# Expert row selection moved from an indirect DMA gather to one-hot matmuls on resident activations, with the expert output tile moved into the shared scratch

A Trainium2 kernel in raw Bass, reviewed for correctness before it was run.

## The reference

~~~python
import jax, jax.numpy as jnp
from jax import lax
import numpy as np
D_MODEL = 1024
BATCH = 1
SEQ = 256
DEPTH = 2
CHUNK = 64
N_EVEN = (DEPTH + 1) // 2
N_ODD = DEPTH // 2
EPS = 1e-6
NEG_INF = -1e30
HEAD_DIM = 64
A_HEADS = 8
A_KV_HEADS = 2
A_GROUP = A_HEADS // A_KV_HEADS
A_WINDOW = 128
A_WIN_CHUNKS = A_WINDOW // CHUNK
B_HEADS = 8
B_LEFT_CHUNKS = 8
B_MAX_REL = 256
A_Q_W = A_HEADS * HEAD_DIM
A_KV_W = A_KV_HEADS * HEAD_DIM
B_W = B_HEADS * HEAD_DIM
IN_W = A_Q_W + 2 * A_KV_W + 3 * B_W
IN_SPLITS = [A_Q_W, A_Q_W + A_KV_W, A_Q_W + 2 * A_KV_W, A_Q_W + 2 * A_KV_W + B_W, A_Q_W + 2 * A_KV_W + 2 * B_W]
MIX_W = A_Q_W + B_W
C_HEADS = 16
C_Q_LORA = 384
C_KV_LORA = 256
C_NOPE = 64
C_ROPE = 32
C_QK = C_NOPE + C_ROPE
C_V = 64
ROPE_THETA = 10000.0
Q_BLOCK = 128
D_FF = 2816
N_EXPERTS = 8
TOP_K = 2
EXPERT_FF = 3584
kernel_name = "hybrid_chunk_causal_swa_u2_mla_moe"
def rms_norm(x, g):
    xf = x.astype(jnp.float32)
    y = xf * lax.rsqrt(jnp.mean(xf * xf, axis=-1, keepdims=True) + EPS)
    return (y * g.astype(jnp.float32)).astype(x.dtype)
def swiglu(h, w_gate, w_up, w_down):
    return (jax.nn.silu(h @ w_gate) * (h @ w_up)) @ w_down
def alibi_slopes(n):
    return jnp.asarray(2.0 ** (-8.0 * np.arange(1, n + 1) / n), dtype=jnp.float32)
def band_indices(n_chunks, back):
    band = (back + 1) * CHUNK
    idx = jnp.arange(n_chunks)[:, None] * CHUNK - back * CHUNK + jnp.arange(band)[None, :]
    return jnp.maximum(idx, 0), idx >= 0
def mixer_a(q, k, v, q_gain, k_gain, sinks):
    b, s = q.shape[:2]
    nc = s // CHUNK
    band = A_WIN_CHUNKS * CHUNK
    q = rms_norm(q, q_gain)
    k = rms_norm(k, k_gain)
    idx, valid = band_indices(nc, A_WIN_CHUNKS - 1)
    kb = jnp.take(k, idx, axis=1)
    vb = jnp.take(v, idx, axis=1)
    qc = q.reshape(b, nc, CHUNK, A_KV_HEADS, A_GROUP, HEAD_DIM)
    sc = jnp.einsum("bcikgd,bcjkd->bckgij", qc, kb).astype(jnp.float32) * (HEAD_DIM ** -0.5)
    dist = jnp.abs(jnp.arange(CHUNK)[:, None] - jnp.arange(band)[None, :] + (band - CHUNK)).astype(jnp.float32)
    slopes = alibi_slopes(A_HEADS).reshape(A_KV_HEADS, A_GROUP)
    sc = sc - slopes[:, :, None, None] * dist
    sc = jnp.where(valid[None, :, None, None, None, :], sc, NEG_INF)
    sink = sinks.astype(jnp.float32).reshape(A_KV_HEADS, A_GROUP)[:, :, None, None]
    m = jnp.maximum(jnp.max(sc, axis=-1, keepdims=True), sink)
    p = jnp.exp(sc - m)
    p = (p / (jnp.sum(p, axis=-1, keepdims=True) + jnp.exp(sink - m))).astype(v.dtype)
    o = jnp.einsum("bckgij,bcjkd->bcikgd", p, vb)
    return o.reshape(b, s, A_HEADS * HEAD_DIM)
def mixer_b(q, k, v, q_gain, k_gain, rel_bias):
    b, s = q.shape[:2]
    nc = s // CHUNK
    band = (B_LEFT_CHUNKS + 1) * CHUNK
    q = rms_norm(q, q_gain)
    k = rms_norm(k, k_gain)
    idx, valid = band_indices(nc, B_LEFT_CHUNKS)
    kb = jnp.take(k, idx, axis=1)
    vb = jnp.take(v, idx, axis=1)
    qc = q.reshape(b, nc, CHUNK, B_HEADS, HEAD_DIM)
    sc = jnp.einsum("bcihd,bcjhd->bchij", qc, kb).astype(jnp.float32) * (HEAD_DIM ** -0.5)
    rel = jnp.arange(CHUNK)[:, None] - jnp.arange(band)[None, :] + (band - CHUNK)
    rel = jnp.clip(rel, -B_MAX_REL, B_MAX_REL) + B_MAX_REL
    sc = sc + rel_bias.astype(jnp.float32)[:, rel]
    sc = jnp.where(valid[None, :, None, None, :], sc, NEG_INF)
    p = jax.nn.softmax(sc, axis=-1).astype(v.dtype)
    o = jnp.einsum("bchij,bcjhd->bcihd", p, vb)
    return o.reshape(b, s, B_HEADS * HEAD_DIM)
def rope_tables(s):
    pos = jnp.arange(s, dtype=jnp.float32)
    inv_freq = 1.0 / (ROPE_THETA ** (jnp.arange(0, C_ROPE, 2, dtype=jnp.float32) / C_ROPE))
    ang = pos[:, None] * inv_freq[None, :]
    ang = jnp.concatenate([ang, ang], axis=-1)
    return jnp.cos(ang), jnp.sin(ang)
def apply_rope(x, cos, sin):
    half = x.shape[-1] // 2
    rot = jnp.concatenate([-x[..., half:], x[..., :half]], axis=-1)
    return (x.astype(jnp.float32) * cos[None, :, None, :] + rot.astype(jnp.float32) * sin[None, :, None, :]).astype(x.dtype)
def mixer_c(h, w_dq, q_a_gain, w_uq, w_dkv, kv_a_gain, w_ukv, q_gain, k_gain, w_o):
    b, s, _ = h.shape
    cq = rms_norm(h @ w_dq, q_a_gain)
    q = (cq @ w_uq).reshape(b, s, C_HEADS, C_QK)
    ckv_kr = h @ w_dkv
    ckv = rms_norm(ckv_kr[..., :C_KV_LORA], kv_a_gain)
    k_rope = ckv_kr[..., C_KV_LORA:]
    kv = (ckv @ w_ukv).reshape(b, s, C_HEADS, C_NOPE + C_V)
    k_nope, v = kv[..., :C_NOPE], kv[..., C_NOPE:]
    k = jnp.concatenate([k_nope, jnp.broadcast_to(k_rope[:, :, None, :], (b, s, C_HEADS, C_ROPE))], axis=-1)
    q = rms_norm(q, q_gain)
    k = rms_norm(k, k_gain)
    cos, sin = rope_tables(s)
    q = jnp.concatenate([q[..., :C_NOPE], apply_rope(q[..., C_NOPE:], cos, sin)], axis=-1)
    k = jnp.concatenate([k[..., :C_NOPE], apply_rope(k[..., C_NOPE:], cos, sin)], axis=-1)
    nb = s // Q_BLOCK
    q_blocks = q.reshape(b, nb, Q_BLOCK, C_HEADS, C_QK).transpose(1, 0, 2, 3, 4)
    key_chunk = jnp.arange(s) // CHUNK
    scale = C_QK ** -0.5
    def block(args):
        qb, blk = args
        sc = jnp.einsum("bqhd,bkhd->bhqk", qb, k).astype(jnp.float32) * scale
        q_chunk = (blk * Q_BLOCK + jnp.arange(Q_BLOCK)) // CHUNK
        mask = key_chunk[None, :] <= q_chunk[:, None]
        sc = jnp.where(mask[None, None], sc, NEG_INF)
        p = jax.nn.softmax(sc, axis=-1).astype(v.dtype)
        return jnp.einsum("bhqk,bkhd->bqhd", p, v)
    o = lax.map(block, (q_blocks, jnp.arange(nb)))
    o = o.transpose(1, 0, 2, 3, 4).reshape(b, s, C_HEADS * C_V)
    return o @ w_o
def moe_swiglu(h, router, e_gate, e_up, e_down):
    b, s, d = h.shape
    xt = h.reshape(b * s, d)
    logits = (xt @ router).astype(jnp.float32)
    top_vals, top_idx = lax.top_k(logits, TOP_K)
    w = jax.nn.softmax(top_vals, axis=-1)
    gates = jnp.einsum("nk,nke->ne", w, jax.nn.one_hot(top_idx, N_EXPERTS, dtype=jnp.float32)).astype(h.dtype)
    out = jnp.zeros_like(xt)
    for e in range(N_EXPERTS):
        out = out + gates[:, e:e + 1] * swiglu(xt, e_gate[e], e_up[e], e_down[e])
    return out.reshape(b, s, d)
def setup_inputs(seed: int = 0) -> dict:
    key = jax.random.key(seed)
    ks = iter(jax.random.split(key, 32))
    def w(shape, fan_in):
        return jax.random.normal(next(ks), shape, jnp.float32) * (fan_in ** -0.5)
    def gain(shape):
        return 1.0 + 0.02 * jax.random.normal(next(ks), shape, jnp.float32)
    return {
        "x": jax.random.normal(next(ks), (BATCH, SEQ, D_MODEL), jnp.float32),
        "ev_attn_norm": gain((N_EVEN, D_MODEL)),
        "ev_w_in": w((N_EVEN, D_MODEL, IN_W), D_MODEL),
        "ev_a_q_norm": gain((N_EVEN, HEAD_DIM)),
        "ev_a_k_norm": gain((N_EVEN, HEAD_DIM)),
        "ev_a_sinks": 0.5 * jax.random.normal(next(ks), (N_EVEN, A_HEADS), jnp.float32),
        "ev_b_q_norm": gain((N_EVEN, HEAD_DIM)),
        "ev_b_k_norm": gain((N_EVEN, HEAD_DIM)),
        "ev_b_rel_bias": 0.1 * jax.random.normal(next(ks), (N_EVEN, B_HEADS, 2 * B_MAX_REL + 1), jnp.float32),
        "ev_w_out": w((N_EVEN, MIX_W, D_MODEL), MIX_W),
        "ev_ffn_norm": gain((N_EVEN, D_MODEL)),
        "ev_w_gate": w((N_EVEN, D_MODEL, D_FF), D_MODEL),
        "ev_w_up": w((N_EVEN, D_MODEL, D_FF), D_MODEL),
        "ev_w_down": w((N_EVEN, D_FF, D_MODEL), D_FF),
        "od_attn_norm": gain((N_ODD, D_MODEL)),
        "od_w_dq": w((N_ODD, D_MODEL, C_Q_LORA), D_MODEL),
        "od_q_a_norm": gain((N_ODD, C_Q_LORA)),
        "od_w_uq": w((N_ODD, C_Q_LORA, C_HEADS * C_QK), C_Q_LORA),
        "od_w_dkv": w((N_ODD, D_MODEL, C_KV_LORA + C_ROPE), D_MODEL),
        "od_kv_a_norm": gain((N_ODD, C_KV_LORA)),
        "od_w_ukv": w((N_ODD, C_KV_LORA, C_HEADS * (C_NOPE + C_V)), C_KV_LORA),
        "od_q_norm": gain((N_ODD, C_QK)),
        "od_k_norm": gain((N_ODD, C_QK)),
        "od_w_o": w((N_ODD, C_HEADS * C_V, D_MODEL), C_HEADS * C_V),
        "od_ffn_norm": gain((N_ODD, D_MODEL)),
        "od_router": w((N_ODD, D_MODEL, N_EXPERTS), D_MODEL),
        "od_e_gate": w((N_ODD, N_EXPERTS, D_MODEL, EXPERT_FF), D_MODEL),
        "od_e_up": w((N_ODD, N_EXPERTS, D_MODEL, EXPERT_FF), D_MODEL),
        "od_e_down": w((N_ODD, N_EXPERTS, EXPERT_FF, D_MODEL), EXPERT_FF),
    }
def reference(x, ev_attn_norm, ev_w_in, ev_a_q_norm, ev_a_k_norm, ev_a_sinks, ev_b_q_norm, ev_b_k_norm,
              ev_b_rel_bias, ev_w_out, ev_ffn_norm, ev_w_gate, ev_w_up, ev_w_down,
              od_attn_norm, od_w_dq, od_q_a_norm, od_w_uq, od_w_dkv, od_kv_a_norm, od_w_ukv,
              od_q_norm, od_k_norm, od_w_o, od_ffn_norm, od_router, od_e_gate, od_e_up, od_e_down):
    b, s, _ = x.shape
    for layer in range(DEPTH):
        i = layer // 2
        if layer % 2 == 0:
            h = rms_norm(x, ev_attn_norm[i])
            proj = h @ ev_w_in[i]
            a_q, a_k, a_v, b_q, b_k, b_v = jnp.split(proj, IN_SPLITS, axis=-1)
            out_a = mixer_a(a_q.reshape(b, s, A_HEADS, HEAD_DIM),
                            a_k.reshape(b, s, A_KV_HEADS, HEAD_DIM),
                            a_v.reshape(b, s, A_KV_HEADS, HEAD_DIM),
                            ev_a_q_norm[i], ev_a_k_norm[i], ev_a_sinks[i])
            out_b = mixer_b(b_q.reshape(b, s, B_HEADS, HEAD_DIM),
                            b_k.reshape(b, s, B_HEADS, HEAD_DIM),
                            b_v.reshape(b, s, B_HEADS, HEAD_DIM),
                            ev_b_q_norm[i], ev_b_k_norm[i], ev_b_rel_bias[i])
            x = x + jnp.concatenate([out_a, out_b], axis=-1) @ ev_w_out[i]
            h = rms_norm(x, ev_ffn_norm[i])
            x = x + swiglu(h, ev_w_gate[i], ev_w_up[i], ev_w_down[i])
        else:
            h = rms_norm(x, od_attn_norm[i])
            x = x + mixer_c(h, od_w_dq[i], od_q_a_norm[i], od_w_uq[i], od_w_dkv[i], od_kv_a_norm[i],
                            od_w_ukv[i], od_q_norm[i], od_k_norm[i], od_w_o[i])
            h = rms_norm(x, od_ffn_norm[i])
            x = x + moe_swiglu(h, od_router[i], od_e_gate[i], od_e_up[i], od_e_down[i])
    return x
_drawn_inputs = setup_inputs
def setup_inputs(seed=0):
    import zlib
    import numpy as np
    out = dict(_drawn_inputs(seed))
    spreads = {}
    factors = {'ev_attn_norm': 4.529,
     'ev_a_k_norm': 3.171,
     'ev_a_sinks': 5.145,
     'ev_b_q_norm': 7.709,
     'ev_b_k_norm': 3.019,
     'od_q_a_norm': 4.307,
     'od_kv_a_norm': 8.0,
     'od_q_norm': 4.085,
     'od_k_norm': 4.319,
     'od_ffn_norm': 8.0}
    for name, (base, spread) in spreads.items():
        noise = np.random.default_rng([zlib.crc32(name.encode()), seed]).standard_normal(out[name].shape)
        drawn = base * np.exp(spread * noise) if base else spread * noise
        out[name] = __import__('jax').numpy.asarray(drawn.astype(out[name].dtype))
    for name, factor in factors.items():
        out[name] = (out[name] * factor).astype(out[name].dtype)
    return out
~~~

## The kernel before

This version passed the check below.

Parts that the change does not touch are left out, as marked.

~~~python
from contextlib import ExitStack
import numpy as np
import concourse.bass as bass
from concourse import mybir
ALU = mybir.AluOpType
ACT = mybir.ActivationFunctionType
AX = mybir.AxisListType
F32 = mybir.dt.float32
F32R = mybir.dt.float32r
I32 = mybir.dt.int32
U32 = mybir.dt.uint32
P = 128
D = 1024
KD = D // P
SEQ = 256
TB = SEQ // P
CHUNK = 64
EPS = 1e-6
NEG = -1e30
LEAST = -3e38
HD = 64
A_HEADS, A_KV, B_HEADS = 8, 2, 8
IN_W = 2304
MAX_REL = 256
C_HEADS, C_NOPE, C_ROPE, C_V = 16, 64, 32, 64
C_QK = C_NOPE + C_ROPE
Q_LORA, KV_LORA = 384, 256
D_FF = 2816
N_EXP = 8
E_FF = 3584
CAP = 128
CAP_N = 64
OVER = 3
PAIRS = N_EXP // 2
SLOTS = 2 * (PAIRS + OVER)
OVER_AT = SLOTS + 1
NW = 512
RING = 7
PIECE = KD * NW
SPLITS = 4
QUARTER = PIECE // 4
LEAD = SPLITS
E_PLACES = 7 * (0, 1, 2, 3, 4) + (0, 1, 2, 3) + 9 * (0, 1, 2, 3, 4)
AHEAD = 4
HEADS0 = A_HEADS + B_HEADS
HEADS = HEADS0 + C_HEADS
KBUFS = 4
LANES = 128 + 256
E_RING = 8
E_PIECE = RING * PIECE // E_RING
E_KIND = 8
E_PIECES = 3 * E_KIND
E_UNITS = E_PIECE // NW
HALF_K = 14
G_BANK = (4, 5, 0, 1, 2, 3, 6)
U_BANK = (7, 4, 5, 0, 1, 2, 3)
D_BANK = (4, 5)
T_BANK = (6, 7)
N_BLOCKS = ((0, 512), (512, 512), (1024, 512), (1536, 256))
N_TURNS = ((0, 4), (4, 4), (8, 4), (12, 2))
N_T_BANK = (0, 2)
N_D_BANK = 6
PLAIN = 2
NOBODY = 4.0 * SEQ
Q_GROUPS = ((0, 5), (5, 10), (10, 16))
ORDER0 = (0, 5, 4, 1, 2, 7, 6, 3, 8, 9, 10, 11, 12, 13, 14, 15)
TILE0 = (0, 1, 0, 1, 2, 3, 2, 3, 4, 4, 5, 5, 6, 6, 7, 7)
TURN_STEP = {3: (2, 3), 7: (4,), 9: (5,), 11: (6,), 13: (7,)}
STEPS0 = HEADS0 + 5
IN_COLS = ((0, NW), (NW, NW), (2 * NW, NW), (3 * NW, NW // 2), (3 * NW + NW // 2, NW))
IN_FIRST = 16
SLOT = {0: (16,), 1: (17,), 3: (18,), 5: (19,),
        9: (20,), 11: (21,), 13: (22,), 15: (23,), 17: (24,), 19: (25,), 20: (26, 27)}
O_ORDER = ((0, 0), (0, 2), (0, 4), (1, 0), (0, 6), (1, 2), (1, 4), (1, 6))
O_AFTER = 2
O_TILES = {9: (0,), 12: (1,), 15: (2,), 16: (3,), 17: (4,), 18: (5,), 19: (6,), 20: (7,)}
O_SPLIT = {3: 1, 5: 2, 8: 3, 12: 4, 16: 5, 18: 6, 19: 7, 20: 8}
ROW_ORDER = {("out", 0): (0, 2, 1, 3)}
A_Q, A_K, A_V, B_Q, B_K, B_V = 0, 512, 640, 768, 1280, 1792
C_ID, C_TRI, C_IOTA, C_DIST, C_MASK, C_ROT = 0, 128, 256, 384, 768, 1152
C_TOK = C_ROT + TB * 2 * C_ROPE
C_ALL = C_TOK + TB
G_FWD = {0: 0, 1: KD, 2: 2 * KD, 3: 3 * KD}
G_QA = 4 * KD
G_KVA = G_QA + Q_LORA // P
G_AQ = G_KVA + KV_LORA // P
G_AK, G_BQ, G_BK, G_CQ, G_CK = (G_AQ + i for i in range(1, 6))
G_ALL = G_CK + 1
# ... lines 89 to 120 left out
def plan(w):
    pieces, quarters = [], []
    def add(stage, src, nk, n, place, kind="", c=0):
# ... lines 124 to 127 left out
        pieces.append(dict(stage=stage, src=src, nk=nk, n=n, place=place, kind=kind, c=c, per=per,
                           q0=first, q1=len(quarters)))
    def cols(ap, c0, n):
        return ap[0, :, c0:c0 + n].rearrange("(k p) n -> p k n", p=P)
    for j, (c0, n) in enumerate(IN_COLS):
# ... lines 133 to 169 left out
E_ORDER = quarter_order()
# ... lines 171 to 189 left out
def trunk(nc, a, out):
# ... lines 191 to 195 left out
    NQ = len(quarters)
    EQ = E_PIECES * E_UNITS // 2
# ... lines 198 to 203 left out
    with ExitStack() as ctx:
        def sb(name, shape, dt=F32):
            return ctx.enter_context(nc.sbuf_tensor(name, shape, dt))
        def sem(name):
            return ctx.enter_context(nc.semaphore(name))
# ... lines 209 to 239 left out
        NORM = 66
# ... lines 241 to 276 left out
        bank = [ctx.enter_context(nc.psum_tensor(f"bank{i}", [P, NW], F32)) for i in range(8)]
# ... lines 278 to 409 left out
        LAST_CHUNK = (D_FF - 1) // NW
# ... lines 411 to 431 left out
        idx_t = sb("idx_t", [P, 3], U32)
        idx_next, idx_cur, zero_u = (idx_t[:, i:i + 1] for i in range(3))
        gates = sb("gates", [P, 7])
        lower = gates[:, 6:7]
        next_pair, cur_pair = gates[:, 0:2], gates[:, 2:4]
        gate_cur, rinv_cur, seen_rows, seen_y = (gates[:, i:i + 1] for i in range(2, 6))
        oh = act_t
        e_hi_at = [w_hi[:, p, :].rearrange("p (a n) -> p a n", a=8) for p in range(SPLITS)]
        e_hi_at += [hT_hi[:, :, CAP:2 * CAP]]
        e_lo_at = [w_lo[:, p, :].rearrange("p (a n) -> p a n", a=8) for p in range(SPLITS)]
        e_lo_at += [hT_lo[:, :, CAP:2 * CAP]]
        eT_hi = aT_hi[:, :, :].rearrange("p a n -> p (a n)")
        eT_lo = aT_lo[:, :, :].rearrange("p a n -> p (a n)")
        he = h[:, 0, :]
        ye = h[:, 1, :]
        ye_act = flat[:, 0:E_FF]
        n_act = flat[:, 0:E_FF // 2]
        n_actT = flat[:, E_FF // 2:E_FF]
        n_rowsT = flat[:, E_FF:E_FF + NW].rearrange("p (a n) -> p a n", a=4)
        ring_flat = ring[:, :, :].rearrange("p a b -> p (a b)")
        key, rank, narrow_by = (cnt[:, i, :] for i in (4, 5, 6))
        higher = kr[:, :, :].rearrange("p t n -> p (t n)").rearrange("p (e f) -> p e f", e=N_EXP)
        chosen = kr[:, :, :].rearrange("p t n -> p (t n)").rearrange("p (a b e) -> p a b e", a=PAIRS, b=2)
        spread = ones[:, :].rearrange("p (t j e) -> p t j e", t=TB, j=N_EXP)
        h_rows = nc.dram_tensor("h_rows", (SEQ, D), F32, kind="Internal").ap()
        h_halves = h_rows.rearrange("s (b d) -> (s b) d", b=2)
        out_halves = out[0].rearrange("s (b d) -> (s b) d", b=2)
        router = y[:, 0:KD * N_EXP]
        logitsT = y[0:N_EXP, NW:NW + SEQ]
        logits_done = sem("logits_done")
        logits_copied = sem("logits_copied")
        spare_ready = sem("spare_ready")
        mask_ready = sem("mask_ready")
        counted = sem("counted")
        route_ready = sem("route_ready")
# ... lines 467 to 476 left out
        e_once = sem("e_once")
        n_rows = sem("n_rows")
        n_used = sem("n_used")
        n_silu = sem("n_silu")
        n_block = sem("n_block")
        n_hidden = sem("n_hidden")
        n_turned = sem("n_turned")
        n_actT_ready = sem("n_actT_ready")
        sorted_ready = sem("sorted_ready")
        h_stored = sem("h_stored")
        x_stored = sem("x_stored")
        placed = sem("placed")
        idx_ready = sem("idx_ready")
        idx_taken = sem("idx_taken")
        gate_taken = sem("gate_taken")
        gathered = sem("gathered")
        rows_turned = sem("rows_turned")
        y_ready = sem("y_ready")
        scattered = sem("scattered")
        FACTOR = {"in": (NORM, rinv_ready, 1), "dq": (NORM, rinv_ready, 3), "dkv": (NORM, rinv_ready, 3),
                  "uq": (2, lat_rinv, 1), "ukv": (64, lat_rinv, 2)}
        HEAD_SUMS0 = 5
        SPLIT_FIRST = {1: "ffn", 2: "dq"}
        ROW_ENDS = [pieces[stage_pieces(s)[-1]]["q1"] - 1 for s in ("out", "ffn")]
        X_ADDS = {0: 0, 1: 4, 2: 8, 3: 12}
        TURNS = 16 * E_PIECES // E_RING
# ... lines 503 to 518 left out
        def _(sp):
            def load_rows(which):
                if which == "bias":
                    for dst, keys in ((bias0, P), (bias1, 2 * P)):
                        src = bass.AP(a["ev_b_rel_bias"].tensor, MAX_REL + 1 - P,
                                      [[1, P], [2 * MAX_REL + 1, B_HEADS], [1, keys]])
                        sp.dma_start(dst, src).then_inc(braw_loaded, 16)
# ... lines 526 to 612 left out
        def experts_pe(pe, three, turn_norm):
# ... lines 614 to 624 left out
            for t in range(TB):
                pe.wait_ge(x_added, X_ADDS[3] - TB + t + 1)
                for k in range(KD // 2, KD):
                    mm = pe.transpose(late_bank(k)[:, t * P:(t + 1) * P], xres[:, t, k * P:(k + 1) * P], ident)
                    if t == TB - 1:
                        mm.then_inc(hT_turned, 1)
# ... lines 631 to 635 left out
            for t in range(TB):
                mm = pe.transpose(bank[4][:, SEQ + t * N_EXP:SEQ + (t + 1) * N_EXP],
                                  logitsT[:, t * P:(t + 1) * P], ident[0:N_EXP, 0:N_EXP])
            mm.then_inc(logits_done, 1)
            idle_matmuls(9)
            pe.wait_ge(mask_ready, 1)
            mask = lambda t: route[:, 0, t * N_EXP:(t + 1) * N_EXP]
            tri = cst[:, C_TRI:C_TRI + P]
            pe.matmul(bank[5][:, 0:8], tri, mask(0), start=True, stop=True)
            pe.matmul(bank[5][:, 8:16], ones[:, :], mask(0), start=True, stop=False)
            pe.matmul(bank[5][:, 8:16], tri, mask(1), start=False, stop=True)
            pe.matmul(bank[5][:, 16:24], ones[:, :], mask(0), start=True, stop=False)
            pe.matmul(bank[5][:, 16:24], ones[:, :], mask(1), start=False, stop=True).then_inc(counted, 1)
            idle_matmuls(6)
            def first_rows():
                pe.wait_ge(h_ready, 2)
                pe.wait_ge(first_hot, 1)
                for k in range(KD):
                    for t in range(TB):
                        mm = pe.matmul(bank[1 + k // 4 * 2][:, (k % 4) * P:(k % 4 + 1) * P],
                                       h[:, t, k * P:(k + 1) * P], oh[:, t, 0:CAP], start=(t == 0), stop=(t == 1))
                    if k % 4 == 3:
                        mm.then_inc(rows_turned, 1)
            def place():
                for t in range(TB):
                    mm = pe.matmul(bank[7][:, 0:3], oh[:, t, 0:CAP], pick_t[:, t, :], start=(t == 0), stop=(t == 1))
                mm.then_inc(placed, 1)
            def turn_rows():
                for k in range(KD):
                    mm = pe.transpose(bank[1 + k // 4 * 2][:, (k % 4) * P:(k % 4 + 1) * P],
                                      he[:, k * P:(k + 1) * P], ident)
                    if k % 4 == 3:
                        mm.then_inc(rows_turned, 1)
            def out(b):
                return bank[b][:, :].rearrange("p (a n) -> p a n", a=4)
            def quarter(s, n):
                pe.wait_ge(lo_ready, upto(s, EQ, NQ + n + 1))
                for m, u in enumerate(units_at(n)):
                    wh, wl = (at[place_of(n)][:, 4 * m:4 * m + 4, :] for at in (e_hi_at, e_lo_at))
                    kind, k, b = unit_of(u)
                    if kind == "down":
                        half = slice(k % 8 * P, (k % 8 + 1) * P)
# ... lines 678 to 682 left out
            def wide(s):
                def turn(g):
                    pe.wait_ge(e_hidden, upto(s, E_UNITS, 4 if g < 3 else E_UNITS))
                    for b in range(4):
                        half, r = divmod(4 * g + b, HALF_K)
                        at = half * HALF_K * P
                        mm = pe.transpose(bank[T_BANK[g % 2]][:, b * P:(b + 1) * P],
                                          ye_act[:, at + r:at + HALF_K * P:HALF_K], ident)
                    mm.then_inc(e_turned, 1)
                up0 = E_KIND * E_UNITS // 2
                down0 = 2 * up0
                for n in range(EQ):
# ... lines 695 to 698 left out
                    if n == up0:
                        pe.wait_ge(idx_ready, upto(s, 2, 2))
                    if up0 <= n < up0 + 4:
                        pe.wait_ge(e_silu, upto(s, E_UNITS, min(2 * (n - up0) + 1, E_UNITS - 1)))
# ... lines 703 to 708 left out
                    if n >= down0 and (n - down0) % 4 == 1 and n + 4 < EQ:
                        turn((n - down0) // 4 + 1)
                    if n == 1 and opening(s):
                        pe.wait_ge(slot_ready, 1)
                        place()
                    if n == 21:
                        pe.wait_ge(slot_ready, upto(s, 2, 2))
                        place()
                    if n == 72:
                        pe.wait_ge(gathered, upto(s, 32, 16))
                        for b in range(4):
                            mm = pe.transpose(bank[0][:, b * P:(b + 1) * P], he[:, b * P:(b + 1) * P], ident)
                        mm.then_inc(rows_turned, 2)
            def narrow(s):
                def turn(g):
                    pe.wait_ge(n_hidden, upto(s, 4, 2 if g == 0 else 4))
                    first, tiles = N_TURNS[g]
                    for b in range(tiles):
                        half, r = divmod(first + b, HALF_K // 2)
                        at = half * HALF_K * P // 2
                        mm = pe.transpose(bank[N_T_BANK[g % 2]][:, b * P:(b + 1) * P],
                                          n_act[:, at + r:at + HALF_K * P // 2:HALF_K // 2], ident)
                    mm.then_inc(n_turned, 1)
                def both(dst, n, left, rights, first, final):
                    for g in range(2):
                        mm = pe.matmul(dst[g * CAP_N:(g + 1) * CAP_N, 0:n], left, rights[g], start=first, stop=final)
                    return mm
                def here(i):
                    pe.wait_ge(e_arrived[i % E_RING], upto(s, 2 * TURNS, TURNS + piece_arrived(i)))
                pe.wait_ge(n_rows, upto(s, 1, 1))
                for i in range(2 * E_KIND):
                    up, k = divmod(i, E_KIND)
                    here(i)
                    if i == E_KIND:
                        pe.wait_ge(y_ready, upto(s, 2, 1))
                        pe.wait_ge(idx_ready, upto(s, 2, 3))
                    w = e_ring(i).rearrange("p (m g) -> p g m", g=2)
                    left = n_rowsT[:, k % 4, k // 4 * CAP_N:(k // 4 + 1) * CAP_N]
                    for b, (at, n) in enumerate(N_BLOCKS):
                        mm = both(bank[4 * up + b], n, left, [w[:, g, at:at + n] for g in range(2)], k == 0, k == KD - 1)
# ... lines 749 to 756 left out
                for k in range(2 * HALF_K):
# ... lines 758 to 760 left out
                    if k % 8 == 0:
                        pe.wait_ge(n_actT_ready, upto(s, 4, k // 8 + 1))
                    left = n_actT[:, k // 2 * P + k % 2 * CAP_N:k // 2 * P + (k % 2 + 1) * CAP_N]
                    at = k * D
                    mm = both(bank[N_D_BANK], NW, left, [ring_flat[:, at + g * NW:at + (g + 1) * NW] for g in range(2)],
                              k == 0, k == 2 * HALF_K - 1)
                    if any((E_UNITS * (j + 1) - 1) // 2 == k for j in range(E_KIND)):
                        mm.then_inc(n_used, 1)
                    if k % 8 == 2 and k + 8 < 2 * HALF_K + 4:
                        turn(k // 8 + 1)
                    if k == 20:
                        pe.wait_ge(gathered, upto(s, 32, 32))
                        turn_rows()
            first_rows()
            wide((None, 0))
            pe.wait_ge(route_ready, 1)
            over = pe.value_load(ids[0:1, OVER_AT:OVER_AT + 1], min_val=0, max_val=OVER)
            last = over + (PAIRS - 1)
            for pair in range(PLAIN):
                narrow((None, pair))
                wide((None, pair + 1))
            with pe.Fori(0, over + (PAIRS - 1 - PLAIN)) as u:
                narrow((u, PLAIN))
# ... lines 784 to 786 left out
        def _(pe):
            normed = {stage_pieces(s)[0]: n for n, s in enumerate(("in", "ffn", "dq"))}
            def three(dst, hi, lo, whi, wlo, first, final):
                pe.matmul(dst, hi, whi, start=first, stop=False)
                pe.matmul(dst, lo, whi, start=False, stop=False)
                return pe.matmul(dst, hi, wlo, start=False, stop=final)
            def product(q, dst, s_hi, s_lo, ks=None):
                n, k0, kn = quarters[q]
# ... lines 795 to 811 left out
            def flags(p, k):
                if p["kind"] == "rows":
                    return k == 0 and p["c"] == 0, k == p["nk"] - 1 and p["c"] == 1
                if p["kind"] != "down":
# ... lines 816 to 822 left out
            def turn_norm(n, banks=range(4)):
                for b in banks:
# ... lines 825 to 828 left out
                    for kk in range(2):
                        for t in range(TB):
                            k = 2 * b + kk
                            at = kk * SEQ + t * P
                            mm = pe.transpose(norm_bank(n, b)[:, at:at + P], xres[:, t, k * P:(k + 1) * P], ident)
                    mm.then_inc(hT_turned, 1)
            def turn_latents(ks, src, of):
# ... lines 836 to 1032 left out
            pe.wait_ge(gains_loaded, 16)
            pe.transpose(bank[7][:, 0:G_ALL], g_rows, ident[0:G_ALL, 0:G_ALL]).then_inc(gains_turned, 1)
            idle_matmuls(3)
            turn_norm(0, (0, 1))
# ... lines 1037 to 1057 left out
            experts_pe(pe, three, turn_norm)
        def eights(ap):
            return ap.rearrange("p (a n) -> p a n", a=8)
        def experts_act(act, link):
            act.wait_ge(gain_row_loaded, 32)
# ... lines 1063 to 1071 left out
            def high(k):
# ... lines 1073 to 1075 left out
                act.activation(hT_hi[:, k, :], src, ACT.Copy,
                               scale=g_cols[:, G_FWD[3] + k:G_FWD[3] + k + 1]).then_inc(hT_hi_ready, 1)
            def first_split(q):
                if new_piece(q):
# ... lines 1080 to 1092 left out
                high(k)
            link(half_squares(1, NORM))
            for t in range(TB):
                o = act.activation(rt[:, NORM + t:NORM + t + 1], ss[:, NORM + t:NORM + t + 1], ACT.Sqrt,
                                   bias=ss[:, 2 + t:3 + t], scale=1.0 / D)
            o.then_inc(norm_sqrt, 1)
            act.activation(rt[:, 0:1], eps[:, 0:1], ACT.Exp)
            for q in range(AHEAD - 2, AHEAD):
                first_split(q)
            act.wait_ge(h_ready, 2)
            act.dma_start(h_rows.rearrange("(t p) d -> p t d", p=P), h[:, :, :]).then_inc(h_stored, 16)
            act.wait_ge(mask_ready, 1)
            act.wait_ge(rinv_ready, 4)
            for t in range(TB):
                o = act.activation(route[:, 13, t:t + 1], route[:, 12, t:t + 1], ACT.Exp,
                                   scale=rinv[:, NORM + t:NORM + t + 1])
            o.then_inc(e_once, 1)
            def take_gathered(first):
                for m in range(2):
                    act.wait_ge(rows_turned, first + m)
                    act.activation(hT_hi[:, 4 * m:4 * m + 4, 0:CAP],
                                   bank[1 + 2 * m][:, :].rearrange("p (a n) -> p a n", a=4), ACT.Copy)\
# ... lines 1115 to 1117 left out
            def split(s, n):
# ... lines 1119 to 1122 left out
                act.activation(e_hi_at[place_of(n)], eights(e_quarter(n)), ACT.Copy).then_inc(hi_ready, 1)
            def next_pair_taken(s, slot):
                act.wait_ge(y_ready, upto(s, 2, slot + 1))
                act.wait_ge(idx_ready, upto(s, 2, slot + 2))
                act.activation(cur_pair, next_pair, ACT.Copy).then_inc(gate_taken, 1)
            def wide(s):
# ... lines 1129 to 1133 left out
                for n in range(EQ):
                    if n + AHEAD < EQ:
                        split(s, n + AHEAD)
                    if n == 4 and opening(s):
                        act.wait_ge(idx_ready, 1)
                        act.activation(cur_pair, next_pair, ACT.Copy).then_inc(gate_taken, 1)
                    ended = ended_banks("gate", n)
                    if ended:
                        act.wait_ge(quarter_used, upto(s, EQ, NQ + n + 1))
                        act.wait_ge(x_stored, 16)
                    for b in ended:
                        act.activation(ye_act[:, b * NW:(b + 1) * NW], bank[G_BANK[b]][:, :], ACT.Silu, scale=rinv_cur)\
                           .then_inc(e_silu, 1)
                    if n == down0 - 2:
                        turned(0)
                    if n >= down0 and (n - down0) % 4 == 1 and n + 4 < EQ:
                        turned((n - down0) // 4 + 1)
                    if n == 73:
                        act.wait_ge(rows_turned, upto(s, 4, 4))
                        act.activation(n_rowsT, bank[0][:, :].rearrange("p (a n) -> p a n", a=4), ACT.Copy)\
                           .then_inc(n_rows, 1)
                act.wait_ge(quarter_used, upto(s, EQ, NQ + EQ))
                act.wait_ge(gate_taken, upto(s, 2, 1))
                act.wait_ge(idx_taken, upto(s, 2, 1))
                for half in range(2):
                    o = act.activation(ye[:, half * NW:(half + 1) * NW], bank[D_BANK[half]][:, :], ACT.Copy,
                                       scale=gate_cur)
                o.then_inc(y_ready, 1)
                next_pair_taken(s, 0)
            def narrow(s, after):
                act.wait_ge(gate_taken, upto(s, 2, 2))
                for b, (at, n) in enumerate(N_BLOCKS):
                    if b < 3:
                        act.wait_ge(n_block, upto(s, 6, b + 1))
                    else:
                        act.wait_ge(n_used, upto(s, E_PIECES, E_KIND))
                    act.activation(n_act[:, at:at + n], bank[b][:, 0:n], ACT.Silu, scale=rinv_cur).then_inc(n_silu, 1)
                for g, (first, tiles) in enumerate(N_TURNS):
                    act.wait_ge(n_turned, upto(s, 4, g + 1))
                    act.activation(n_actT[:, first * P:(first + tiles) * P], bank[N_T_BANK[g % 2]][:, 0:tiles * P],
                                   ACT.Copy).then_inc(n_actT_ready, 1)
# ... lines 1175 to 1179 left out
                act.wait_ge(gate_taken, upto(s, 2, 2))
                act.wait_ge(idx_taken, upto(s, 2, 2))
                act.activation(ye[:, 0:NW], bank[N_D_BANK][:, :], ACT.Copy, scale=gate_cur).then_inc(y_ready, 1)
                next_pair_taken(s, 1)
                if after:
# ... lines 1185 to 1198 left out
        def _(act):
# ... lines 1200 to 1237 left out
            def norm(n):
# ... lines 1239 to 1243 left out
                for k in range(KD):
# ... lines 1245 to 1252 left out
                    act.activation(hT_hi[:, k, :], bank[k // 2][:, (k % 2) * SEQ:(k % 2 + 1) * SEQ], ACT.Copy,
                                   scale=g_cols[:, G_FWD[n] + k:G_FWD[n] + k + 1]).then_inc(hT_hi_ready, 1)
                if n in SPLIT_FIRST:
                    split_to(pieces[stage_pieces(SPLIT_FIRST[n])[0]]["q0"] + LEAD)
# ... lines 1257 to 1298 left out
            def heads0():
                act.wait_ge(rows_loaded, 48)
                for i in range(STEPS0):
# ... lines 1302 to 1326 left out
                    if i in TURN_STEP:
# ... lines 1328 to 1332 left out
                        else:
                            act.activation(qT0[:, u % 2, :], bank[0][:, 0:SEQ], ACT.Copy,
                                           scale=g_cols[:, G_BQ:G_BQ + 1])
                            act.activation(kT_of(u), bank[0][:, SEQ:2 * SEQ], ACT.Copy,
                                           scale=g_cols[:, G_BK:G_BK + 1]).then_inc(qkT_ready, 2)
                    n = i - 5
                    if 0 <= n < HEADS0 and n % 2:
# ... lines 1340 to 1533 left out
        def experts_dve(dve, projection, split_to, link):
            R = lambda i: route[:, i, :].rearrange("p (t e) -> p t e", e=N_EXP)
# ... lines 1536 to 1546 left out
            def gained(half):
                at = slice(half * NW, (half + 1) * NW)
                for t in range(TB):
                    o = dve.tensor_tensor(h[:, t, at], xres[:, t, at], acf[:, at], ALU.mult)
                o.then_inc(h_ready, 1)
            def between(j):
                if j == 0:
# ... lines 1554 to 1601 left out
            for t in range(TB):
                o = dve.tensor_scalar(oh[:, t, 0:CAP], iota, R(8)[:, t, 0:1], None, ALU.is_equal)
            o.then_inc(first_hot, 1)
            dve.wait_ge(norm_sqrt, 4)
            dve.reciprocal(rinv[:, NORM:NORM + TB], rt[:, NORM:NORM + TB]).then_inc(rinv_ready, 1)
# ... lines 1607 to 1614 left out
            def take_placed():
                dve.tensor_scalar(idx_next, bank[7][:, 0:1], NOBODY, None, ALU.add)
                dve.tensor_copy(next_pair, bank[7][:, 1:3]).then_inc(idx_ready, 1)
            def take_halves_placed():
                dve.tensor_scalar(idx_next, bank[7][:, 0:1], 2.0, lower, ALU.mult, ALU.add)
                dve.tensor_copy(next_pair, bank[7][:, 1:3]).then_inc(idx_ready, 1)
            def take_gathered(first):
                for m in range(2):
# ... lines 1623 to 1635 left out
            link(dve.tensor_reduce(rank, higher, AX.X, ALU.add))
            link(dve.tensor_scalar(narrow_by, rank, PAIRS - 0.5, float(CAP - CAP_N), ALU.is_gt, ALU.mult))
            link(dve.tensor_tensor(cnt[:, 7, :], cnt[:, 0, :], narrow_by, ALU.add))
            link(dve.tensor_scalar(cnt[:, 1, :], cnt[:, 7, :], float(CAP) + 0.5, None, ALU.is_gt))
# ... lines 1640 to 1642 left out
            def split(s, n):
                dve.wait_ge(hi_ready, upto(s, EQ, NQ + n + 1))
                dve.tensor_tensor(e_lo_at[place_of(n)], eights(e_quarter(n)), e_hi_at[place_of(n)].bitcast(F32),
                                  ALU.subtract).then_inc(lo_ready, 1)
            def next_cur(s, slot):
                at = bass.ds(upto(s, 2, slot + 1), 1)
                dve.tensor_copy(pick_t[:, :, 1:2], gate_t[:, :, at])
                dve.tensor_copy(cur[:, :].unsqueeze(2), pos_t[:, :, at]).then_inc(cur_ready, 1)
                dve.wait_ge(cur_ready, upto(s, 2, slot + 1))
            def placed_again(s, slot):
                dve.wait_ge(placed, upto(s, 2, slot + 2))
                dve.wait_ge(gate_taken, upto(s, 2, slot + 1))
                dve.wait_ge(idx_taken, upto(s, 2, slot + 1))
            def wide(s):
                def turned(g):
# ... lines 1658 to 1662 left out
                for n in range(EQ):
# ... lines 1664 to 1673 left out
                    if n == down0 - 2:
                        turned(0)
                    if n + AHEAD < EQ and ended:
                        split(s, n + AHEAD)
                    if n == 2 and opening(s):
                        dve.wait_ge(placed, 1)
                        take_placed()
                    if n == 18:
                        dve.wait_ge(sorted_ready, 1)
                        next_cur(s, 0)
                        for t in range(TB):
                            o = dve.tensor_scalar(oh[:, t, 0:CAP].rearrange("p (b n) -> p b n", b=2),
                                                  iota[:, 0:CAP_N].unsqueeze(1).to_broadcast([P, 2, CAP_N]),
                                                  cur[:, t:t + 1], None, ALU.is_equal)
                        o.then_inc(slot_ready, 1)
                    if n == 24:
                        placed_again(s, 0)
                        take_halves_placed()
                    if n >= down0 and (n - down0) % 4 == 1 and n + 4 < EQ:
                        turned((n - down0) // 4 + 1)
            def narrow(s, after):
                dve.wait_ge(spare_ready, 1)
                next_cur(s, 1)
                for t in range(TB):
                    o = dve.tensor_scalar(oh[:, t, 0:CAP], iota, cur[:, t:t + 1], None, ALU.is_equal)
                o.then_inc(slot_ready, 1)
                placed_again(s, 1)
                take_placed()
                for b, (at, n) in enumerate(N_BLOCKS):
                    if b < 3:
                        dve.wait_ge(n_block, upto(s, 6, b + 4))
                    else:
# ... lines 1706 to 1725 left out
        def _(dve):
# ... lines 1727 to 1747 left out
            def norm(n):
                if n == 0:
                    dve.wait_ge(gains_turned, 1)
                    link(dve.tensor_copy(g_cols[:, :], bank[7][:, 0:G_ALL]))
                    dve.tensor_scalar(g_cols[:, G_AQ:G_AQ + 1], g_cols[:, G_AQ:G_AQ + 1], HD ** -0.5, None, ALU.mult)
                    dve.tensor_scalar(g_cols[:, G_BQ:G_BQ + 1], g_cols[:, G_BQ:G_BQ + 1], HD ** -0.5, None, ALU.mult)\
                       .then_inc(gain_cols_ready, 1)
                    dve.wait_ge(gain_cols_ready, 1)
# ... lines 1756 to 2091 left out
        def _(pool):
# ... lines 2093 to 2146 left out
            pool.wait_ge(head_rinv, 2)
            for c in range(C_HEADS):
                if c == 4:
                    pool.wait_ge(head_rinv, 3)
                make_k(c)
            pool.wait_ge(pv_done, HEADS)
            pool.dma_start(acf[:, 0:D], a["od_ffn_norm"].to_broadcast([P, D])).then_inc(gain_row_loaded, 16)
            pool.dma_start(router.rearrange("p (k e) -> p k e", e=N_EXP),
                           a["od_router"][0].rearrange("(k p) e -> p k e", p=P)).then_inc(gain_row_loaded, 16)
            def gather(dst, src):
                pool.indirect_dma_start(dst, None, src, bass.IndirectOffsetOnAxis(ap=idx_next, axis=0),
                                        bounds_check=src.shape[0] - 1, oob_is_err=False).then_inc(gathered, 16)
            link(pool.memset(zero_u, 0))
            R = lambda i: route[:, i, :].rearrange("p (t e) -> p t e", e=N_EXP)
            wide = lambda v: v.unsqueeze(2).to_broadcast([P, TB, N_EXP])
            w1, w2 = route[:, 15, 0:TB], route[:, 15, TB:2 * TB]
            pool.memset(gate_t[:, :, N_EXP:], 0.0)
            pool.memset(pos_t[:, :, N_EXP:], -1.0)
            link(pool.memset(ids_f[:, 0:SLOTS], 0.0))
            pool.wait_ge(weighed, 1)
            link(pool.tensor_tensor(w2, route[:, 13, 0:TB], w1, ALU.mult))
# ... lines 2168 to 2191 left out
            pool.wait_ge(sorted_ready, 1)
            pool.wait_ge(idx_ready, 1)
            pool.tensor_copy(idx_cur, idx_next).then_inc(idx_taken, 1)
            link(by_slot(ids_f[:, 0:N_EXP].unsqueeze(1), [iota_e], 1))
            link(pool.tensor_tensor(R(1), R(8), narrow_by.unsqueeze(1).to_broadcast([P, TB, N_EXP]), ALU.add))
# ... lines 2197 to 2200 left out
            for o in range(OVER):
                slot = N_EXP + 2 * o
                pool.tensor_copy(pos_t[:, :, slot + 1:slot + 2], cst[:, C_TOK:C_TOK + TB].unsqueeze(2))
                link(pool.tensor_scalar(cnt[:, 3, :], cnt[:, 2, :], float(o), None, ALU.is_equal))
                link(pool.tensor_tensor(cnt[:, 3, :], cnt[:, 3, :], cnt[:, 1, :], ALU.mult))
                pick = cnt[:, 3, :].unsqueeze(1).to_broadcast([P, TB, N_EXP])
                link(pool.tensor_tensor(R(9), R(1), pick, ALU.mult))
                link(row_sum(pos_t[:, :, slot], R(9), R(3)))
                link(pool.tensor_scalar(pos_t[:, :, slot], pos_t[:, :, slot], -1.0, None, ALU.add))
                link(pool.tensor_tensor(R(9), R(6), pick, ALU.mult))
                link(row_sum(gate_t[:, :, slot], R(9), R(3)))
                link(pool.tensor_tensor(cnt[:, 3, :], cnt[:, 3, :], cst[:, C_IOTA:C_IOTA + N_EXP], ALU.mult))
                link(row_sum(ids_f[:, slot:slot + 1], cnt[:, 3:4, :], cnt[:, 0:1, :]))
            pool.tensor_copy(ids[0:1, 0:SLOTS], ids_f[0:1, 0:SLOTS]).then_inc(spare_ready, 1)
            over = pool.value_load(ids[0:1, OVER_AT:OVER_AT + 1], min_val=0, max_val=OVER)
            pool.wait_ge(x_stored, 16)
            pool.wait_ge(h_stored, 16)
            def exchange(s, slot, dst, rows, to, results):
                pool.wait_ge(idx_ready, upto(s, 2, slot + 2))
                pool.wait_ge(rows_turned, upto(s, 4, 2 * slot + 2))
                pool.tensor_tensor(seen_rows, g_cols[:, 0:1], g_cols[:, 0:1], ALU.add)
                gather(dst, rows)
                pool.wait_ge(y_ready, upto(s, 2, slot + 1))
                pool.tensor_tensor(seen_y, g_cols[:, 0:1], g_cols[:, 0:1], ALU.add)
                pool.indirect_dma_start(to, bass.IndirectOffsetOnAxis(ap=idx_cur, axis=0), results, None,
                                        bounds_check=to.shape[0] - 1, oob_is_err=False, compute_op=ALU.add)\
                    .then_inc(scattered, 16)
                pool.wait_ge(gathered, upto(s, 32, 16 * (slot + 1)))
                pool.wait_ge(scattered, upto(s, 32, 16 * (slot + 1)))
                pool.tensor_tensor(idx_cur, idx_next, zero_u, ALU.add).then_inc(idx_taken, 1)
            def wide(s):
                exchange(s, 0, he[:, 0:NW], h_halves, out[0], ye)
            def narrow(s):
                exchange(s, 1, he, h_rows, out_halves, ye[:, 0:NW])
            last = over + (PAIRS - 1)
            wide((None, 0))
            for pair in range(PLAIN):
                narrow((None, pair))
                wide((None, pair + 1))
            with pool.Fori(0, over + (PAIRS - 1 - PLAIN)) as u:
                narrow((u, PLAIN))
                wide((u, PLAIN + 1))
            narrow((last, 0))
    return
_INS = ["x", "ev_w_in", "ev_a_sinks", "ev_b_rel_bias", "ev_w_out", "ev_w_gate", "ev_w_up", "ev_w_down", "od_w_dq",
        "od_w_uq", "od_w_dkv", "od_w_ukv", "od_q_norm", "od_k_norm", "od_w_o", "od_ffn_norm", "od_router",
        "od_e_gate", "od_e_up", "od_e_down"]
def kernel(**inputs):
    import concourse.bacc as _bacc
    from concourse.bass_utils import run_bass_kernel_spmd as _run
    nc = _bacc.Bacc("TRN2", target_bir_lowering=False, num_devices=1)
    arrays, args = {}, {}
    given = {name: np.ascontiguousarray(inputs[name]) for name in _INS}
    given["const"] = constants()
    given["gains"] = gain_rows(inputs)
    for name, v in given.items():
        arrays[f"in_{name}_dram"] = v
        args[name] = nc.dram_tensor(f"in_{name}_dram", v.shape, mybir.dt.from_np(v.dtype), kind="ExternalInput").ap()
    out = nc.dram_tensor("out_0_dram", (1, SEQ, D), F32, kind="ExternalOutput").ap()
    trunk(nc, args, out)
    r = _run(nc, [arrays], core_ids=[0])
    return r.results[0]["out_0_dram"]
~~~

## The change

The activations `h` stay in SBUF for the whole expert phase. Each pair's token rows are picked, already transposed, by multiplying `h` with the one-hot matrix `oh`. This removes the DRAM copy `h_rows`, the indirect gather and the PE transposes of gathered rows. The expert result `ye`, which used to sit over `h`, moves to the front of `flat`. New waits on `idx_taken` and `rows_turned` protect `flat` from the scatter still reading it and `oh` from being rewritten too early.

~~~diff
--- before.py
+++ after.py
@@ -441,10 +441,9 @@
         e_lo_at = [w_lo[:, p, :].rearrange("p (a n) -> p a n", a=8) for p in range(SPLITS)]
         e_lo_at += [hT_lo[:, :, CAP:2 * CAP]]
         eT_hi = aT_hi[:, :, :].rearrange("p a n -> p (a n)")
         eT_lo = aT_lo[:, :, :].rearrange("p a n -> p (a n)")
-        he = h[:, 0, :]
-        ye = h[:, 1, :]
+        ye = flat[:, 0:D]
         ye_act = flat[:, 0:E_FF]
         n_act = flat[:, 0:E_FF // 2]
         n_actT = flat[:, E_FF // 2:E_FF]
         n_rowsT = flat[:, E_FF:E_FF + NW].rearrange("p (a n) -> p a n", a=4)
@@ -452,10 +451,8 @@
         key, rank, narrow_by = (cnt[:, i, :] for i in (4, 5, 6))
         higher = kr[:, :, :].rearrange("p t n -> p (t n)").rearrange("p (e f) -> p e f", e=N_EXP)
         chosen = kr[:, :, :].rearrange("p t n -> p (t n)").rearrange("p (a b e) -> p a b e", a=PAIRS, b=2)
         spread = ones[:, :].rearrange("p (t j e) -> p t j e", t=TB, j=N_EXP)
-        h_rows = nc.dram_tensor("h_rows", (SEQ, D), F32, kind="Internal").ap()
-        h_halves = h_rows.rearrange("s (b d) -> (s b) d", b=2)
         out_halves = out[0].rearrange("s (b d) -> (s b) d", b=2)
         router = y[:, 0:KD * N_EXP]
         logitsT = y[0:N_EXP, NW:NW + SEQ]
         logits_done = sem("logits_done")
@@ -482,15 +479,13 @@
         n_hidden = sem("n_hidden")
         n_turned = sem("n_turned")
         n_actT_ready = sem("n_actT_ready")
         sorted_ready = sem("sorted_ready")
-        h_stored = sem("h_stored")
         x_stored = sem("x_stored")
         placed = sem("placed")
         idx_ready = sem("idx_ready")
         idx_taken = sem("idx_taken")
         gate_taken = sem("gate_taken")
-        gathered = sem("gathered")
         rows_turned = sem("rows_turned")
         y_ready = sem("y_ready")
         scattered = sem("scattered")
         FACTOR = {"in": (NORM, rinv_ready, 1), "dq": (NORM, rinv_ready, 3), "dkv": (NORM, rinv_ready, 3),
@@ -646,27 +641,26 @@
             pe.matmul(bank[5][:, 8:16], tri, mask(1), start=False, stop=True)
             pe.matmul(bank[5][:, 16:24], ones[:, :], mask(0), start=True, stop=False)
             pe.matmul(bank[5][:, 16:24], ones[:, :], mask(1), start=False, stop=True).then_inc(counted, 1)
             idle_matmuls(6)
-            def first_rows():
-                pe.wait_ge(h_ready, 2)
-                pe.wait_ge(first_hot, 1)
+            def picked_rows():
                 for k in range(KD):
                     for t in range(TB):
                         mm = pe.matmul(bank[1 + k // 4 * 2][:, (k % 4) * P:(k % 4 + 1) * P],
                                        h[:, t, k * P:(k + 1) * P], oh[:, t, 0:CAP], start=(t == 0), stop=(t == 1))
                     if k % 4 == 3:
                         mm.then_inc(rows_turned, 1)
+            def picked_narrow_rows():
+                for k in range(KD):
+                    at = k % 4 * P + k // 4 * CAP_N
+                    for t in range(TB):
+                        mm = pe.matmul(bank[0][:, at:at + CAP_N], h[:, t, k * P:(k + 1) * P], oh[:, t, 0:CAP_N],
+                                       start=(t == 0), stop=(t == 1))
+                mm.then_inc(rows_turned, 2)
             def place():
                 for t in range(TB):
                     mm = pe.matmul(bank[7][:, 0:3], oh[:, t, 0:CAP], pick_t[:, t, :], start=(t == 0), stop=(t == 1))
                 mm.then_inc(placed, 1)
-            def turn_rows():
-                for k in range(KD):
-                    mm = pe.transpose(bank[1 + k // 4 * 2][:, (k % 4) * P:(k % 4 + 1) * P],
-                                      he[:, k * P:(k + 1) * P], ident)
-                    if k % 4 == 3:
-                        mm.then_inc(rows_turned, 1)
             def out(b):
                 return bank[b][:, :].rearrange("p (a n) -> p a n", a=4)
             def quarter(s, n):
                 pe.wait_ge(lo_ready, upto(s, EQ, NQ + n + 1))
@@ -714,12 +708,9 @@
                     if n == 21:
                         pe.wait_ge(slot_ready, upto(s, 2, 2))
                         place()
                     if n == 72:
-                        pe.wait_ge(gathered, upto(s, 32, 16))
-                        for b in range(4):
-                            mm = pe.transpose(bank[0][:, b * P:(b + 1) * P], he[:, b * P:(b + 1) * P], ident)
-                        mm.then_inc(rows_turned, 2)
+                        picked_narrow_rows()
             def narrow(s):
                 def turn(g):
                     pe.wait_ge(n_hidden, upto(s, 4, 2 if g == 0 else 4))
                     first, tiles = N_TURNS[g]
@@ -768,11 +759,12 @@
                         mm.then_inc(n_used, 1)
                     if k % 8 == 2 and k + 8 < 2 * HALF_K + 4:
                         turn(k // 8 + 1)
                     if k == 20:
-                        pe.wait_ge(gathered, upto(s, 32, 32))
-                        turn_rows()
-            first_rows()
+                        picked_rows()
+            pe.wait_ge(h_ready, 2)
+            pe.wait_ge(first_hot, 1)
+            picked_rows()
             wide((None, 0))
             pe.wait_ge(route_ready, 1)
             over = pe.value_load(ids[0:1, OVER_AT:OVER_AT + 1], min_val=0, max_val=OVER)
             last = over + (PAIRS - 1)
@@ -1098,10 +1090,8 @@
             o.then_inc(norm_sqrt, 1)
             act.activation(rt[:, 0:1], eps[:, 0:1], ACT.Exp)
             for q in range(AHEAD - 2, AHEAD):
                 first_split(q)
-            act.wait_ge(h_ready, 2)
-            act.dma_start(h_rows.rearrange("(t p) d -> p t d", p=P), h[:, :, :]).then_inc(h_stored, 16)
             act.wait_ge(mask_ready, 1)
             act.wait_ge(rinv_ready, 4)
             for t in range(TB):
                 o = act.activation(route[:, 13, t:t + 1], route[:, 12, t:t + 1], ACT.Exp,
@@ -1140,8 +1130,9 @@
                     ended = ended_banks("gate", n)
                     if ended:
                         act.wait_ge(quarter_used, upto(s, EQ, NQ + n + 1))
                         act.wait_ge(x_stored, 16)
+                        act.wait_ge(idx_taken, upto(s, 2, 1))
                     for b in ended:
                         act.activation(ye_act[:, b * NW:(b + 1) * NW], bank[G_BANK[b]][:, :], ACT.Silu, scale=rinv_cur)\
                            .then_inc(e_silu, 1)
                     if n == down0 - 2:
@@ -1161,8 +1152,9 @@
                 o.then_inc(y_ready, 1)
                 next_pair_taken(s, 0)
             def narrow(s, after):
                 act.wait_ge(gate_taken, upto(s, 2, 2))
+                act.wait_ge(idx_taken, upto(s, 2, 2))
                 for b, (at, n) in enumerate(N_BLOCKS):
                     if b < 3:
                         act.wait_ge(n_block, upto(s, 6, b + 1))
                     else:
@@ -1679,8 +1671,9 @@
                         dve.wait_ge(placed, 1)
                         take_placed()
                     if n == 18:
                         dve.wait_ge(sorted_ready, 1)
+                        dve.wait_ge(rows_turned, upto(s, 4, 2))
                         next_cur(s, 0)
                         for t in range(TB):
                             o = dve.tensor_scalar(oh[:, t, 0:CAP].rearrange("p (b n) -> p b n", b=2),
                                                   iota[:, 0:CAP_N].unsqueeze(1).to_broadcast([P, 2, CAP_N]),
@@ -1692,8 +1685,9 @@
                     if n >= down0 and (n - down0) % 4 == 1 and n + 4 < EQ:
                         turned((n - down0) // 4 + 1)
             def narrow(s, after):
                 dve.wait_ge(spare_ready, 1)
+                dve.wait_ge(rows_turned, upto(s, 4, 4))
                 next_cur(s, 1)
                 for t in range(TB):
                     o = dve.tensor_scalar(oh[:, t, 0:CAP], iota, cur[:, t:t + 1], None, ALU.is_equal)
                 o.then_inc(slot_ready, 1)
@@ -2152,11 +2146,8 @@
             pool.wait_ge(pv_done, HEADS)
             pool.dma_start(acf[:, 0:D], a["od_ffn_norm"].to_broadcast([P, D])).then_inc(gain_row_loaded, 16)
             pool.dma_start(router.rearrange("p (k e) -> p k e", e=N_EXP),
                            a["od_router"][0].rearrange("(k p) e -> p k e", p=P)).then_inc(gain_row_loaded, 16)
-            def gather(dst, src):
-                pool.indirect_dma_start(dst, None, src, bass.IndirectOffsetOnAxis(ap=idx_next, axis=0),
-                                        bounds_check=src.shape[0] - 1, oob_is_err=False).then_inc(gathered, 16)
             link(pool.memset(zero_u, 0))
             R = lambda i: route[:, i, :].rearrange("p (t e) -> p t e", e=N_EXP)
             wide = lambda v: v.unsqueeze(2).to_broadcast([P, TB, N_EXP])
             w1, w2 = route[:, 15, 0:TB], route[:, 15, TB:2 * TB]
@@ -2213,26 +2204,21 @@
                 link(row_sum(ids_f[:, slot:slot + 1], cnt[:, 3:4, :], cnt[:, 0:1, :]))
             pool.tensor_copy(ids[0:1, 0:SLOTS], ids_f[0:1, 0:SLOTS]).then_inc(spare_ready, 1)
             over = pool.value_load(ids[0:1, OVER_AT:OVER_AT + 1], min_val=0, max_val=OVER)
             pool.wait_ge(x_stored, 16)
-            pool.wait_ge(h_stored, 16)
-            def exchange(s, slot, dst, rows, to, results):
-                pool.wait_ge(idx_ready, upto(s, 2, slot + 2))
-                pool.wait_ge(rows_turned, upto(s, 4, 2 * slot + 2))
-                pool.tensor_tensor(seen_rows, g_cols[:, 0:1], g_cols[:, 0:1], ALU.add)
-                gather(dst, rows)
+            def results(s, slot, to, rows):
                 pool.wait_ge(y_ready, upto(s, 2, slot + 1))
                 pool.tensor_tensor(seen_y, g_cols[:, 0:1], g_cols[:, 0:1], ALU.add)
-                pool.indirect_dma_start(to, bass.IndirectOffsetOnAxis(ap=idx_cur, axis=0), results, None,
+                pool.indirect_dma_start(to, bass.IndirectOffsetOnAxis(ap=idx_cur, axis=0), rows, None,
                                         bounds_check=to.shape[0] - 1, oob_is_err=False, compute_op=ALU.add)\
                     .then_inc(scattered, 16)
-                pool.wait_ge(gathered, upto(s, 32, 16 * (slot + 1)))
+                pool.wait_ge(idx_ready, upto(s, 2, slot + 2))
                 pool.wait_ge(scattered, upto(s, 32, 16 * (slot + 1)))
                 pool.tensor_tensor(idx_cur, idx_next, zero_u, ALU.add).then_inc(idx_taken, 1)
             def wide(s):
-                exchange(s, 0, he[:, 0:NW], h_halves, out[0], ye)
+                results(s, 0, out[0], ye)
             def narrow(s):
-                exchange(s, 1, he, h_rows, out_halves, ye[:, 0:NW])
+                results(s, 1, out_halves, ye[:, 0:NW])
             last = over + (PAIRS - 1)
             wide((None, 0))
             for pair in range(PLAIN):
                 narrow((None, pair))
~~~

## The check

The check is the build for the chip, then a run in the instruction-level simulator with its race detector on. The run must end, and the outputs must be finite and agree with the reference within bounds. The ways it can end:

A. it passes
B. a data race: two accesses to the same memory (SBUF, PSUM or DRAM) that nothing orders, a PSUM bank conflict among them
C. a semaphore race: a wait that different increments can meet, or an increment or clear that is not ordered with a wait and can change what the wait sees
D. deadlock or hang: instructions wait on each other for ever, whether the build finds the cycle, the simulator stops, or the run times out
E. NaN or inf turns up in an output or on the way
F. wrong values: finite, but they differ from the reference by more than the check allows
G. a read of memory that was never written or still holds another tile's data, or an access out of bounds
H. the build refuses the kernel: no space, an operand or instruction that the hardware rules do not allow, or a check of the builder such as low-precision accumulation
I. the chip stops the program with an error

## The review, before the run

**`ye` over `ye_act` and `n_act` (`flat`).**
- At the end of a wide pass, ACT writes columns 0:1024 after `quarter_used` reaches `NQ + EQ`. The last PE transpose of `ye_act` is `turn(6)` at n = 77, so every PE read is finished. DVE's product precedes those transposes through `e_hidden`.
- In a narrow pass, ACT has waited for all four `n_turned` before it writes `ye[:, 0:NW]`. `n_actT` (1792:3584) and `n_rowsT` (3584:4096) are disjoint from `ye`.

**Scatter still reading `ye`.**
- `idx_taken` is 1 after the first copy, then rises by one per `results`, after the `scattered` wait.
- Narrow p waits for 2p+2, so the scatter of wide p is done.
- Wide p waits for 2p+1 before its first silu at n = 22, so the scatter of narrow p−1 is done.
- DVE's in-place product follows `e_silu` or `n_silu` and inherits this order.

**`idx_cur`.** The scatter no longer waits on `idx_ready` first, so its order after the `idx_cur` write needs another path. That path is `y_ready`: ACT waits for `idx_taken` at 2p+1 (wide) or 2p+2 (narrow) before writing `ye`. Pool's overwrite of `idx_cur` waits for both `scattered` and `idx_ready`. DVE rewrites `idx_next` only after `idx_taken`.

**`oh`, which now lives longer.**
- `rows_turned` runs 2 (first pick), 4 (n = 72), 6 (narrow k = 20), and then adds 4 per pair.
- DVE waits for 4p+2 before rewriting at n = 18 and for 4p+4 at the start of narrow. Each covers the last pick from the old contents.
- At n = 72, PE has already passed the `slot_ready` wait at n = 21, so it sees the new matrix. Narrow's own `place()` is in lines not shown, but it must wait on `slot_ready` before reading the same `oh`.

**`h`.** Nothing shown writes it after `gained`. PE waits for `h_ready` 2 once, before the first pick. ACT's dropped `h_ready` wait is still covered through PE and `quarter_used` before `flat` is overwritten.

**Layout of the narrow pick.** `at = k % 4 * P + k // 4 * CAP_N` matches the reader `n_rowsT[:, k % 4, k // 4 * CAP_N:...]`. The old transposed halves had the same order. `oh[:, t, 0:CAP_N]` is the first of two equal halves.

**PSUM.**
- Bank 0 at n = 72 is free, because `turn(3)` at n = 65 waited for all seven `e_hidden`.
- Banks 1 and 3 at narrow k = 20 are free after `n_hidden` 4.
- Groups within a bank run one after another. The Trainium skill's PSUM page says `first_mm` clears bits, not data, so a later group's start leaves finished columns intact. The earlier `first_rows` already relied on this.

**Deadlock.**
- Pool's wide scatter needs `y_ready` from ACT, and its later `idx_ready` 2p+2 comes from DVE at n = 24.
- DVE at n = 24 needs only `idx_taken` 2p+1 and an earlier `gate_taken`.
- ACT's new narrow wait needs only that Pool pass. DVE's new waits are on PE work already behind it. No cycle appears, and the loop's register counts have the same form as before.

**Numerics.** A product with 1.0 plus zeros returns the row, as the first pair already did. Empty slots become zero rows instead of stale ones. They carry gate 0, and their scatter index is out of bounds and dropped.

**Build.** The removed names (`he`, `gathered`, `h_stored`, `h_rows`) have no remaining use in the code shown. `flat[:, 0:D]` is a plain two-dimensional slice.

**Least trusted place.** `oh = act_t`, whose allocation is not shown. Formerly it was dead soon after `placed`. Now it must survive the silu writes to `flat` at n = 22 to 27 and narrow's `n_act` and `n_actT`. If `act_t` shared bytes with `flat`, rows would be corrupted or a race reported. The naming suggests a separate tile, but no line shown proves it.

A 77%, B 8%, C 2%, D 4%, E 1%, F 5%, G 1%, H 2%, I 0%.

Forecast: A.

## The result

The version passed the check. It also gave the right result on a Trainium2 chip.

## Why

The change replaces an asynchronous gather with matmuls on resident data. That creates three new lifetimes: `ye` inside `flat`, `oh` kept until the last pick, and `h` kept for the whole expert phase. The first two rest on waits and engine order; for `h`, no printed line writes it after `gained`. No variant with a wait left out was run.

**`ye` in `flat`.** `ye = flat[:, 0:D]` shares columns with `ye_act` and `n_act`, and the scatter reads it while later silu results are due in the same columns.
- `idx_taken` is 1 after the opening copy into `idx_cur`. It rises by one per `results` call, after `pool.wait_ge(scattered, ...)`.
- Taking `upto` to add two per pair, narrow p waits for 2p+2, which follows the scatter of wide p.
- Wide p waits for 2p+1 before its first silu, which follows the scatter of narrow p−1.
- On the printed lines, nothing else orders narrow's first silu after that scatter. `next_pair_taken` waits only on `y_ready` and `idx_ready`, and `n_block`, whose increments are in lines left out, is taken to count PE's finished blocks, gate before up. Without the added line, `n_act[:, at:at + n]` could overwrite bytes the scatter is still reading (not run).
- In the other direction, wide writes `ye` only after `quarter_used` reaches `NQ + EQ`, and narrow only after all four `n_turned` waits. By then PE has read the old columns. `n_actT` and `n_rowsT` begin at columns 1792 and 3584, past `ye`.

**`oh` kept for the pick.** `rows_turned` is 2 after the opening pick. Each pair then adds 2 at `n == 72` and 2 at `k == 20`.
- DVE waits for 4p+2 before rewriting at `n == 18`, and for 4p+4 at the start of narrow. Each count is reached only when the last pick from the old matrix has finished.
- Both waits look back at PE work that needs nothing from the waiting DVE code, so they add no cycle.
- In wide, PE has passed the `slot_ready` wait at `n == 21` before it picks at `n == 72`, so it reads the new matrix.
- Whether other waits in lines left out would also order these accesses is not settled.

**`idx_cur` and `idx_next`.** `results` no longer waits for `idx_ready` before scattering. The `idx_cur` it uses is still complete, because ACT waits for `idx_taken` before writing `ye` and raising `y_ready`. Pool replaces `idx_cur` only after both `idx_ready` and `scattered`. With the gather gone, no printed DMA reads `idx_next`.

**Layout.** The pick writes model-column block k at `at = k % 4 * P + k // 4 * CAP_N`. The reader takes `n_rowsT[:, k % 4, k // 4 * CAP_N:(k // 4 + 1) * CAP_N]`, which is the same place. Plain `k * CAP_N` would have fed the wrong model columns to six of the eight weight blocks (k = 0 and k = 7 land in the same place either way), with finite but wrong values (not run).

**PSUM.** Bank 0 is free at `n == 72`, since `turn(3)` at n = 65 waited for all seven `e_hidden`. Column groups in one bank are opened and closed in turn, so a later `start` cannot disturb an unfinished sum. The Trainium skill's PSUM page says such a start clears the written-bits of the bank and leaves the data.

**Numerics.** Each picked row is a sum of one product with 1.0 and zeros. The rows of the opening wide pass were already picked this way in the version that passed.

**Not settled.** The allocations of `act_t`, `flat` and `h` are left out. The pass and the chip result show no harmful overlap in these runs, not where the bytes lie.

## On a chip

A simulator pass leaves real timing open, above all for the accumulating scatter: the Trainium skill's DMA page says nothing holds the destination between its read and its write, so each scatter must wait for the one before, as the `scattered` wait does. The result on the chip was right, but it covers only the timing met there.

## The review in hindsight

The forecast was right. The deciding step was the count of `idx_taken`: "Narrow p waits for 2p+2, so the scatter of wide p is done." With the matching count for wide, it closed the overlap of `ye` with the silu outputs, the riskiest part of the change. The `rows_turned` count of 2, 4, 6 closed the reuse of `oh`, and comparing `at` with the reader's slice closed the layout.

One claim went further than the printed code. The review says of empty slots that "their scatter index is out of bounds and dropped". For the narrow scatter the index comes from `take_halves_placed`, which adds `lower`, and no printed line sets `lower`. That index path was not changed, so the forecast did not depend on it. The deadlock bullet's "needs only" for DVE at n = 24 also leaves out the `placed` wait, which PE meets at n = 21 and which adds no cycle. The doubt about `act_t` was stated as a doubt, and the runs showed no fault there.

## What to carry to other kernels

When a buffer moves into shared scratch, list every later writer of those columns and find the wait that puts each after the last reader, DMAs included, with counts for each trip. When a gather becomes a matmul on resident data, its operands can live longer, so check that every rewrite of the selector or of the resident data waits for the last product that reads it. When a wait is removed, look for everything it also ordered, and find the path that still orders it.
